# A change to a kernel

A Trainium2 kernel in raw Bass. Each change is traced through the code before it is run; then its result is given, and at the end why.

## The inputs

From the reference program:

~~~python
D_MODEL = 1024
BATCH = 1
SEQ = 512
DEPTH = 1
HEAD_DIM = 128
MIX_WIDTH = D_MODEL
GDN_WIDTH = MIX_WIDTH // 2
RET_WIDTH = MIX_WIDTH - GDN_WIDTH
GDN_HEADS = GDN_WIDTH // HEAD_DIM
RET_HEADS = RET_WIDTH // HEAD_DIM
SHORT_CONV = 4
FFN_CONV = 3
D_FF = ((8 * D_MODEL // 3 + 255) // 256) * 256
CHUNK = 64
RET_ROPE_BASE = 10000.0
EPS = 1e-6
IN_SPLITS = (GDN_WIDTH, GDN_WIDTH, GDN_WIDTH, GDN_WIDTH, GDN_HEADS, GDN_HEADS,
             RET_WIDTH, RET_WIDTH, RET_WIDTH, RET_WIDTH)
IN_COLS = 4 * GDN_WIDTH + 2 * GDN_HEADS + 4 * RET_WIDTH
DEPTH_2 = 2
HEAD_DIM_2 = 64
Q_HEADS = 8
KV_HEADS = 2
GROUP = Q_HEADS // KV_HEADS
ATTN_WIDTH = Q_HEADS * HEAD_DIM_2
KV_WIDTH = KV_HEADS * HEAD_DIM_2
WINDOW = 128
BLOCK = 128
POOL_WIDTH = D_MODEL - ATTN_WIDTH
POOL_WINDOWS = (2, 4, 8, 16)
POOL_GROUPS = len(POOL_WINDOWS)
POOL_GC = POOL_WIDTH // POOL_GROUPS
EVEN_IN = ATTN_WIDTH + 2 * KV_WIDTH + ATTN_WIDTH + POOL_WIDTH + POOL_WIDTH
CONV_WIDTH = D_MODEL
CONV_K = 31
def setup_inputs(seed=0):
    out = dict(first_inputs(seed))
    for name, value in second_inputs(seed + 1).items():
        if name != "x":
            out[name + "_2"] = value
    return out
def setup_inputs(seed=0):
    import zlib
    import numpy as np
    out = dict(_drawn_inputs(seed))
    spreads = {}
    factors = {'gdn_norm_w': 4.504, 'mlp_norm_w': 2.939, 'a_sinks_2': 3.802, 'c_ln_b_2': 4.766}
    for name, (base, spread) in spreads.items():
        noise = np.random.default_rng([zlib.crc32(name.encode()), seed]).standard_normal(out[name].shape)
        drawn = base * np.exp(spread * noise) if base else spread * noise
        out[name] = __import__('jax').numpy.asarray(drawn.astype(out[name].dtype))
    for name, factor in factors.items():
        out[name] = (out[name] * factor).astype(out[name].dtype)
    return out
~~~

## The kernel

This version passes the check below. Parts that the changes do not touch are left out, as marked.

~~~python
import math
from contextlib import ExitStack
import numpy as np
import concourse.bass as bass
from concourse import mybir
P = 128
S = 512
D = 1024
KT = D // P
NB = S // P
H = 4
GW = H * P
# ... lines 13 to 23 left out
CK = 31
# ... lines 25 to 31 left out
VECS = [("attn_norm_w", 8), ("mlp_norm_w", 8), ("final_norm_w", 8), ("pre0", 8), ("pre1", 8),
        ("post0", 8), ("post1", 8), ("pool_scale", 4), ("dw_b", 8), ("ln_g", 8), ("ln_b", 8),
        ("gdn_norm_w", 1)]
VEC_AT, _n = {}, 0
for _name, _rows in VECS:
    VEC_AT[_name] = _n
    _n += _rows
NVEC = _n
U1, U2, U3, U4, U5, U6, U7, U8 = 0, 32, 40, 84, 108, 126, 134, 158
# ... lines 41 to 54 left out
QUADS = (U1, U2, U6, U7)
POOL_SQUARES = 5
# ... lines 57 to 83 left out
def build(nc, a, const, out, x_t):
    ctx = ExitStack()
    with ctx:
# ... lines 87 to 89 left out
        def sem(name):
            return ctx.enter_context(nc.semaphore(name))
        RAW = at("raw", [P, 2, KT, 256], F32, 0)
        WH = at("w_hi", [P, 4, 4, P], F32R, 16384)
        WL = at("w_lo", [P, 4, 4, P], F32R, 24576)
        XA = at("x_a", [P, KT, 2, S], F32R, 32768)
        AR = 65536
        G = 204800
        IDENT = at("ident", [P, P], F32, G)
# ... lines 99 to 101 left out
        VEC = at("vec", [P, NVEC], F32, G + 5120)
        GCW = at("gdn_conv", [P, 4, 12], F32, G + 5120 + 352)
        MCW = at("mlp_conv", [P, 3, 44], F32, G + 5664)
        DCW = at("dw_conv", [P, CK, KT], F32, G + 6208)
# ... lines 106 to 108 left out
        ROWS = at("rows", [P, 6, P], F32, AR)
        V = at("v", [P, H, S], F32, AR + 16384)
        RV = at("ret_v", [P, H, NB, P], F32, AR + 24576)
        XTOK = at("x_tok", [P, NB, D], F32, AR + 32768)
        XT = at("x_t", [P, KT, S], F32, AR + 16384)
# ... lines 114 to 137 left out
        SC = at("scratch", [P, 4, S], F32, AR + 124960)
# ... lines 139 to 203 left out
        REST = at("x_by_token", [P, NB, D], F32, A3)
        YTOK = at("y_by_token", [P, NB, D], F32, A3 + 57344)
        WPOST = at("post_w", [P, D], F32, A3 + 75776)
        PS = ctx.enter_context(nc.psum_tensor("ps", [P, 8, S], F32))
# ... lines 208 to 212 left out
        RLN = LSQ[:, 0, :]
        raw_in = [sem("raw_in0"), sem("raw_in1")]
        w_hi, w_lo = sem("w_hi_ready"), sem("w_lo_ready")
        half_done = sem("half_done")
        bank_free = sem("bank_free")
        op_src, op_hi, op_lo = sem("op_src"), sem("op_hi"), sem("op_lo")
        sq_ready, acc_done = sem("sq_ready"), sem("acc_done")
        sqw_ready, accw_done = sem("weighted_sq_ready"), sem("weighted_acc_done")
        pre0_mean, pre0_rstd = sem("pre0_mean_ready"), sem("pre0_rstd_ready")
# ... lines 222 to 227 stand in the diff
        par_filled, par_ready = sem("par_filled"), sem("par_ready")
        ones_ready = sem("ones_ready")
        conv_ready, silu_done = sem("gdn_conv_ready"), sem("gdn_silu_done")
        ab_split, ab_filled, ab_rows = sem("ab_split"), sem("ab_filled"), sem("ab_rows")
        abt_filled, abt_ready, rcol_ready = sem("abt_filled"), sem("abt_ready"), sem("rcol_ready")
        sp_in, sp_done, gb_ready = sem("softplus_in"), sem("softplus_exp"), sem("g_beta_ready")
        sqk, ssq_filled, r4_ready = sem("kq_squares"), sem("kq_ssq_filled"), sem("kq_norm_ready")
        kq_normed, gu_ready = sem("kq_normed"), sem("gu_ready")
        gc_filled, gc_ready, lb_ready = sem("gc_filled"), sem("gc_ready"), sem("lb_ready")
# ... lines 237 to 280 left out
        def vec(name, k=0):
            c = VEC_AT[name] + k
            return VEC[:, c:c + 1]
        @block.sync
        def _(sp):
            def rows(w, r0, n, c0):
                return w[r0:r0 + n * P, bass.ds(c0, 256)].rearrange("(k p) c -> p k c", p=P)
            def free_slot(p):
                sp.wait_ge(w_lo, split_when_free(p))
            def wide_pair(p, w, r0, c0):
                for k in (0, 2):
                    sp.dma_start(RAW[:, p % 2, 2 * k:2 * k + 4, :].rearrange("p (k t) c -> p k (t c)", t=2),
                                 w[r0 + k * P:r0 + (k + 2) * P, c0:c0 + 512]
                                 .rearrange("(k p) c -> p k c", p=P)).then_inc(raw_in[p % 2], 16)
            def pair(p, slot, w, c0, r0=0, n=8):
                m = n // 2
# ... lines 297 to 326 stand in the diff
            sp.dma_start(ALD[:, 0:4], a["gdn_a_log"][0].rearrange("(a n) -> a n", a=1)
                         .broadcast_to([P, 4])).then_inc(c2_in, 16)
            sp.dma_start(ALD[:, 4:8], a["gdn_dt_bias"][0].rearrange("(a n) -> a n", a=1)
                         .broadcast_to([P, 4])).then_inc(c2_in, 16)
            sp.dma_start(MASK[:, :], const["masks"]).then_inc(c2_in, 16)
            sp.dma_start(CS[:, :, :], const["cos_sin"]).then_inc(c2_in, 16)
            sp.dma_start(DR[:, :, :], const["ret_decay"]).then_inc(c2_in, 16)
            sp.wait_ge(op_src, KT)
            sp.dma_start(x_t, XT[:, :, :]).then_inc(x_kept, 16)
# ... lines 336 to 338 left out
            for p in range(2, 16):
                free_slot(p)
                if wide(2 * p):
                    wide_pair(p, w_in, (p - 6) * 512, starts[6])
                else:
                    pair(p, p % 2, w_in, starts[p])
# ... lines 345 to 356 left out
            with sp.Fori(0, 11) as i:
                for s in range(2):
                    sp.wait_ge(w_lo, i * 8 + 4 * (U3 // 2 + s - 1))
                    pair(0, s, w_up, i * 256 + s * DFF)
            w_down = a["w_down"][0]
            with sp.Fori(0, 2) as i:
                for j in range(6):
                    sp.wait_ge(w_lo, i * 24 + 4 * (U4 // 2 + j - 1))
                    g = j % 3
                    pair(0, j % 2, w_down, i * 512 + 256 * (j // 3), r0=g * D, n=8 if g < 2 else 6)
            w5 = a["a_w_in_2"][0]
            for p in range(U5 // 2, U6 // 2):
# ... lines 369 to 378 left out
                if j == 1:
                    sp.wait_ge(half_done, 2 * U5)
                    sp.dma_start(ALI[:, :, :], const["alibi"]).then_inc(ali_in, 16)
                    sp.dma_start(PW[:, :, :], a["b_pool_w_2"][0].rearrange("g c d -> c g d")) \
                        .then_inc(ali_in, 16)
                    sp.dma_start(ITAB[:, :, :], const["inv_cnt"]).then_inc(ali_in, 16)
# ... lines 385 to 396 left out
            for p in range(U7 // 2, U7 // 2 + 8):
                free_slot(p)
                j = p - U7 // 2
                for ab in range(2):
                    sp.dma_start(RAW[:, p % 2, :, ab * P:(ab + 1) * P],
                                 w7[:, ab * D + j * P:ab * D + (j + 1) * P]
                                 .rearrange("(k p) c -> p k c", p=P)).then_inc(raw_in[p % 2], 16)
                if j == 2:
                    sp.wait_ge(op_src, 40)
                    sp.dma_start(WPOST[:, :], a["post_norm_2"][1:2, :].broadcast_to([P, D])) \
                        .then_inc(wpost_in, 16)
            for p in range(U7 // 2 + 8, U8 // 2):
                free_slot(p)
                pair(p, p % 2, w7, 2 * D + (p - U7 // 2 - 8) * 256)
# ... lines 411 to 444 left out
        def _(gp):
            def split_lo(n, later=0):
                gp.wait_ge(w_hi, later + n + 1)
                nc.gpsimd.tensor_tensor(ring_half(WL, n), raw_half(n), f32(ring_half(WH, n)), SUB) \
                    .then_inc(w_lo, 1)
            def unit(u):
                split_lo(2 * u)
                split_lo(2 * u + 1)
# ... lines 453 to 456 left out
            nc.gpsimd.memset(PAD[:, :, 0:3], 0.0).then_inc(ones_ready, 1)
            def add_squares(st, k0, k1, squares):
                if k0 == 0 and st > 0:
                    gp.wait_ge(rstd_ready, st)
                for k in range(k0, k1):
                    gp.wait_ge(sq_ready, squares_before(st) + k + 1)
                    if k == 0:
                        nc.gpsimd.tensor_copy(ACC[:, :], squares[:, 0, :]).then_inc(acc_done, 1)
                    else:
# ... lines 466 to 477 stand in the diff
            nc.gpsimd.tensor_tensor(LB[:, :, :], LOWER.unsqueeze(1).broadcast_to([P, 16, P]),
                                    BETA.unsqueeze(2).broadcast_to([P, 16, P]), MUL).then_inc(lb_ready, 1)
            unit(14)
            unit(15)
            unit(16)
            gp.wait_ge(dexp, 1)
            nc.gpsimd.tensor_tensor(T[:, :, :], T[:, :, :], UPPER.unsqueeze(1).broadcast_to([P, 16, P]),
                                    MUL).then_inc(dt_ready, 1)
            for u in range(17, U3):
                unit(u)
            with gp.Fori(0, 11) as i:
                for j in range(8):
                    split_lo(2 * U3 + j, i * 8)
            def tap_parts_made():
# ... lines 492 to 496 left out
                nc.gpsimd.tensor_copy(EYE32[:, :], IDENT[:, 0:32]).then_inc(tap_parts, 1)
                for r in range(1, 4):
                    gp.wait_ge(tap_parts, 4 + r)
                    nc.gpsimd.tensor_tensor(EYE32[:, :], EYE32[:, :], IDENT[:, 32 * r:32 * r + 32], ADD) \
                        .then_inc(tap_parts, 1)
                gp.wait_ge(tap_rounded, 1)
                nc.gpsimd.tensor_tensor(DCWL[:, 1:32, :], DCW[:, :, :], f32(DCWH[:, 1:32, :]), SUB) \
                    .then_inc(tap_parts, 1)
                gp.wait_ge(tap_parts, 9)
            def tap_weights(k):
                if k == 1:
                    gp.wait_ge(half_done, 2 * U7)
# ... lines 509 to 519 left out
            for u in range(U4, UNITS):
                split_lo(2 * u)
                split_lo(2 * u + 1)
# ... lines 523 to 532 left out
        def _(act):
# ... lines 534 to 542 left out
            def split_hi(n, i=None):
                p = unit_half(n)[0] // 2
                if n >= UNITS * 2:
                    return
                if i is None:
                    act.wait_ge(raw_in[p % 2], 16 * loads_before(p))
                    if n >= 4:
                        act.wait_ge(half_done, n - 3)
                else:
                    act.wait_ge(raw_in[p % 2], i * 32 + 16 * loads_before(p))
                    act.wait_ge(half_done, i * 8 + n - 3)
                nc.scalar.activation(ring_half(WH, n), raw_half(n), ACT.Copy).then_inc(w_hi, 1)
            def splits(u):
                if u not in QUADS and u - 1 not in QUADS:
                    split_hi(2 * u + 3)
                if u not in QUADS and u + 1 not in QUADS:
                    split_hi(2 * u + 4)
            def operand_hi(src, dst, scale):
                nc.scalar.activation(dst, src, ACT.Copy, scale=scale).then_inc(op_hi, 1)
            def square(st, k, src, dst):
                if k >= 2:
                    act.wait_ge(acc_done, squares_before(st) + k - 1)
                nc.scalar.activation(dst, src, ACT.Square).then_inc(sq_ready, 1)
            def stat(st):
                table(LN_EXP_SET)
                rstd(st)
            def rstd(st):
# ... lines 570 to 584 stand in the diff
                act.wait_ge(conv_ready, u + 1)
                d = KQ[:, u % 4, u // 4, :] if u < 8 else V[:, u - 8, :]
                nc.scalar.activation(d, d, ACT.Silu).then_inc(silu_done, 1)
            def values(c):
                act.wait_ge(tok_filled, 2 * c + 2)
                for h in range(H):
                    nc.scalar.activation(VB[:, h, :], PS[:, 5, h * P:(h + 1) * P], ACT.Copy,
                                         scale=BETA[:, 4 * c + h:4 * c + h + 1]).then_inc(tokv_ready, 1)
            def new_values(c):
# ... lines 594 to 623 left out
            def ret_operand(h):
                act.wait_ge(op_src, 8 + h + 1)
                operand_hi(RV[:, h, :, :].rearrange("p b i -> p (b i)"), XA[:, h, 0, :], 1.0)
            for u in range(U1, U2):
                if u == 15:
                    split_hi(34)
                else:
                    splits(u)
                if u == 0:
                    stat(0)
# ... lines 634 to 654 left out
                if u == 14:
# ... lines 656 to 660 left out
                    split_hi(33)
# ... lines 662 to 699 left out
                if u == 31:
                    weights_t(3)
                    act.wait_ge(half_done, 2 * U2)
# ... lines 703 to 709 left out
                    act.wait_ge(op_src, 12)
# ... lines 711 to 714 left out
            split_hi(2 * U2 + 2)
            split_hi(2 * U2 + 3)
# ... lines 717 to 721 left out
            def head_operand(h):
                act.wait_ge(op_src, 12 + h + 1)
                operand_hi(KQ[:, h, 1, :], XA[:, 4 + h, 0, :], 1.0)
            head_rstd(0)
            head_rstd(1)
            split_hi(2 * U2 + 4)
# ... lines 728 to 731 left out
            split_hi(2 * U2 + 5)
            head_operand(2)
            head_operand(3)
            def from_residual(k):
                act.wait_ge(bank_free, M2 + k + 1)
                operand_hi(RES[:, k, :], XB[:, k, 0, :], vec("mlp_norm_w", k))
# ... lines 738 to 744 left out
            split_hi(2 * U3 + 3)
            stat(1)
# ... lines 747 to 756 left out
            for j in range(4):
                if j > 0:
                    split_hi(2 * (U3 + j) + 3)
                split_hi(2 * (U3 + j) + 4)
                gate_and_product(j, 0)
            with act.Fori(0, 10) as i:
                for j in range(4):
                    split_hi(2 * (U3 + 4 + j) + 3, i)
                    split_hi(2 * (U3 + 4 + j) + 4, i)
                    gate_and_product(j, i * 2 + 2)
            def from_down(k):
                act.wait_ge(bank_free, M4 + k + 1)
                operand_hi(RES[:, k, :], XA[:, k, 0, :], vec("pre0", k))
# ... lines 770 to 772 left out
                nc.scalar.activation(SQW[:, k % 2, :], RES[:, k, :], ACT.Square, scale=vec("final_norm_w", k)) \
# ... lines 774 to 780 left out
            split_hi(2 * U5 + 1)
            from_down(KT - 2)
            split_hi(2 * U5 + 2)
            from_down(KT - 1)
            def final_rstd():
                table(LN_EXP_SET)
                act.wait_ge(stat_filled, 3)
                step(nc.scalar.activation(RFIN[:, :], PS[:, 7, :], ACT.Ln, bias=CB[:, 0:1], scale=1.0 / D))
# ... lines 789 to 801 left out
            for u in range(U5, U6):
# ... lines 803 to 826 left out
                if j == 9:
                    act.wait_ge(py_filled, 1)
                    for g in range(4):
                        nc.scalar.activation(PL[:, g, :], MX[:, g, :], ACT.Copy,
                                             scale=vec("pool_scale", g)).then_inc(py_taken, 1)
                    act.wait_ge(bank_free, M5 + 10)
                    nc.scalar.activation(GA[:, :, :], GA[:, :, :], ACT.Silu).then_inc(gate_done, 1)
                if j == 10:
                    for t in range(4):
                        act.wait_ge(op_src, 24 + t + 1)
# ... lines 837 to 841 left out
            split_hi(2 * U6 + 2)
            split_hi(2 * U6 + 3)
            act.wait_ge(bank_free, M5 + 18)
            nc.scalar.activation(GB[:, 3, :], GB[:, 3, :], ACT.Silu).then_inc(gate_done, 1)
            for g in range(4):
                act.wait_ge(op_src, 28 + g + 1)
                operand_hi(MIXF[:, 4 + g, :], XB[:, 4 + g, 0, :], 1.0)
            split_hi(2 * U6 + 4)
            split_hi(2 * U6 + 5)
            for u in range(U6, U7):
                splits(u)
                k = u - U6
                if k == 1:
                    nc.scalar.activation(DCWH[:, 1:32, :], DCW[:, :, :], ACT.Copy).then_inc(tap_rounded, 1)
# ... lines 856 to 859 left out
            act.wait_ge(half_done, 2 * U7)
            square(4, KT - 1, PS[:, (M6 + KT - 1) % 4, :], SQ3[:, 1, :])
            split_hi(2 * U7 + 2)
            rstd(4)
            split_hi(2 * U7 + 3)
            for k in range(KT):
                if k in (4, 5):
                    split_hi(2 * U7 + k)
                if k == 6:
                    split_hi(2 * U7 + 7)
                act.wait_ge(op_src, 32 + k + 1)
                operand_hi(RES[:, k, :], XA[:, k, 0, :], vec("pre1", k))
                nc.scalar.activation(SQ5[:, k, :], RES[:, k, :], ACT.Square).then_inc(sq_ready, 1)
                if k == 5:
                    split_hi(2 * U7 + 6)
# ... lines 875 to 896 left out
            def ln_tile(k):
                act.wait_ge(ln_in, k + 1)
                nc.scalar.activation(CV[:, k, :], CV[:, k, :], ACT.Silu, bias=vec("ln_b", k)).then_inc(ln_done, 1)
            def ln_operand(k):
                act.wait_ge(op_src, 40 + k + 1)
                operand_hi(CV[:, k, :], XB[:, k, 0, :], 1.0)
            for n in range(24):
                u = U7 + n
                if n >= 3:
                    split_hi(2 * u + 3)
                if n == 3:
                    stat(5)
# ... lines 909 to 914 left out
                if n >= 2:
                    split_hi(2 * u + 4)
# ... lines 917 to 929 left out
            split_hi(2 * U8 + 3)
            for k in range(3, KT + 1):
# ... lines 932 to 936 left out
                split_hi(2 * U8 + k + 1)
# ... lines 938 to 942 left out
            def square_by_token(g, b):
                if b < NB - 1:
                    act.wait_ge(y_done, 3 * g + b + 1)
                else:
                    act.wait_ge(half_done, 2 * U8 + 8 * (g + 1))
# ... lines 948 to 951 left out
            def deviation(b):
                act.wait_ge(yss_ready, b + 1)
                nc.scalar.activation(AS[:, 2, b:b + 1], AS[:, 1, b:b + 1], ACT.Sqrt, bias=CB[:, 0:1],
                                     scale=1.0 / D).then_inc(ysd_ready, 1)
# ... lines 956 to 959 left out
            for k in range(4):
                x_by_token(k)
                if k % 2 == 1:
                    split_hi(2 * U8 + 10 + k // 2)
            for b in range(NB):
                square_by_token(0, b)
            for k in range(4):
                split_hi(2 * U8 + 12 + k)
# ... lines 968 to 977 left out
        def _(dve):
# ... lines 979 to 985 left out
            def tile_done(u):
                dve.wait_ge(half_done, halves_when_done(u))
            def operand_lo(f, src, dst_lo, dst_hi, scale=1.0):
                dve.wait_ge(op_hi, f + 1)
                v.scalar_tensor_tensor(out=dst_lo, in0=src, scalar=scale, in1=f32(dst_hi), op0=MUL, op1=SUB) \
                    .then_inc(op_lo, 1)
            def accumulate(st, k, sq):
                n = squares_before(st) + k
                dve.wait_ge(sq_ready, n + 1)
                if k == 0:
                    v.tensor_copy(ACC[:, :], sq).then_inc(acc_done, 1)
                else:
                    dve.wait_ge(acc_done, n)
                    v.tensor_tensor(ACC[:, :], ACC[:, :], sq, ADD).then_inc(acc_done, 1)
            MX16 = MX.rearrange("p b (h i) -> p (b h) i", h=H)
            def lastdim(ap):
                return ap.unsqueeze(2).broadcast_to([P, 16, P])
# ... lines 1003 to 1027 stand in the diff
                x = PAD[:, u % 2, :]
                v.tensor_tensor(x[:, 3:3 + S], PS[:, u % 4, :], RSTD[:, :], MUL).then_inc(bank_free, 1)
                dve.wait_ge(bank_free, u + 1)
                step(v.tensor_scalar(d, x[:, 3:3 + S], GCW[:, 3, t:t + 1], None, MUL))
                for i in (2, 1):
                    step(v.scalar_tensor_tensor(out=d, in0=x[:, i:i + S], scalar=GCW[:, i, t:t + 1],
                                                in1=d, op0=MUL, op1=ADD))
                v.scalar_tensor_tensor(out=d, in0=x[:, 0:S], scalar=GCW[:, 0, t:t + 1], in1=d,
                                       op0=MUL, op1=ADD).then_inc(conv_ready, 1)
            SWAP = [i ^ 1 for i in range(32)]
            def rotate_tile(u):
# ... lines 1039 to 1043 left out
                v.stream_shuffle(SC[:, u % 2, :], PS[:, u % 4, :], SWAP).then_inc(bank_free, 1)
                dve.wait_ge(bank_free, u + 1)
                step(v.tensor_tensor(SC[:, u % 2, :], SC[:, u % 2, :], CS[:, 1, :], MUL))
                v.tensor_tensor(d, d, SC[:, u % 2, :], ADD).then_inc(rot_ready, 1)
            def level(l):
# ... lines 1049 to 1051 left out
                def part(bank, off):
                    return PS[:, bank, off:off + 256].rearrange("p (h b s) -> p h b s", h=H, s=s)
# ... lines 1054 to 1091 left out
            for u in range(U1, U2):
# ... lines 1093 to 1135 left out
                if u == 16:
# ... lines 1137 to 1143 left out
                    v.scalar_tensor_tensor(out=T[:, :, :], in0=T[:, :, :], scalar=-1.0,
                                           in1=IDENT[:, :].unsqueeze(1).broadcast_to([P, 16, P]),
# ... lines 1146 to 1158 left out
                elif u < 15:
                    pass
                elif u == 15:
# ... lines 1162 to 1170 left out
                elif u < 24:
# ... lines 1172 to 1181 left out
                if u == 30:
                    dve.wait_ge(rr_ready, 2)
                    for h in range(H):
# ... lines 1185 to 1188 left out
                        v.tensor_tensor(o, o, GT[:, h, :], MUL).then_inc(op_src, 1)
            for h in range(H):
                operand_lo(8 + h, RV[:, h, :, :].rearrange("p b i -> p (b i)"), XA[:, h, 1, :], XA[:, h, 0, :])
            for h in range(H + 1):
                if h < H:
                    dve.wait_ge(rr_ready, 2 + h + 1)
                    o = KQ[:, h, 1, :]
                    step(v.scalar_tensor_tensor(out=o, in0=o, scalar=vec("gdn_norm_w"), in1=RR[:, h, :],
# ... lines 1197 to 1199 left out
                    v.tensor_tensor(o, o, GT[:, 4 + h, :], MUL).then_inc(op_src, 1)
                if h >= 1:
                    operand_lo(12 + h - 1, KQ[:, h - 1, 1, :], XA[:, 3 + h, 1, :], XA[:, 3 + h, 0, :])
            def after_residual(k):
                operand_lo(16 + k, RES[:, k, :], XB[:, k, 1, :], XB[:, k, 0, :], vec("mlp_norm_w", k))
                accumulate(1, k, SQ2[:, k % 2, :])
# ... lines 1206 to 1214 left out
            dve.wait_ge(half_done, 2 * U3)
# ... lines 1216 to 1219 left out
            with dve.Fori(0, 11) as i:
                late[0] = i * PER
                for j in range(4):
                    dve.wait_ge(half_done, i * 8 + 2 * (U3 + j + 1))
# ... lines 1224 to 1226 left out
                    w = [MCW[:, q, bass.ds(t, 1)] for q in range(3)]
# ... lines 1228 to 1248 left out
            for k in range(KT):
                tile_done(U4 + 6 * (k // 2) + 4 + k % 2)
                v.tensor_tensor(RES[:, k, :], PS[:, (M4 + k) % 4, :], RES[:, k, :], ADD).then_inc(bank_free, 1)
                operand_lo(24 + k, RES[:, k, :], XA[:, k, 1, :], XA[:, k, 0, :], vec("pre0", k))
                accumulate(2, k, SQ4B[:, k % 2, :])
# ... lines 1254 to 1262 left out
            step(v.scalar_tensor_tensor(out=ACCW[:, :], in0=PS[:, 6, :], scalar=1.0 / D, in1=RFIN[:, :],
# ... lines 1264 to 1267 left out
            for k in range(KT):
                v.scalar_tensor_tensor(out=RES[:, k, :], in0=RES[:, k, :], scalar=vec("final_norm_w", k),
                                       in1=RFIN[:, :], op0=MUL, op1=MUL).then_inc(op_src, 1)
# ... lines 1271 to 1300 left out
            for u in range(U5, U6):
# ... lines 1302 to 1308 left out
                bank = PS[:, (M5 + n) % 4, :]
                dst = (QS[:, n, :] if n < 4 else KS[:, :] if n == 4 else SQ3[:, 0, :] if n == 5 else
                       GA[:, n - 6, :] if n < 10 else UPD[:, 0, 16:] if n < 14 else GB[:, n - 14, :])
                v.tensor_tensor(dst, bank, RSTD[:, :], MUL).then_inc(bank_free, 1)
# ... lines 1313 to 1315 left out
                if n == 16:
                    dve.wait_ge(ov_taken, 8)
                    dve.wait_ge(gate_done, 3)
                    for t in range(4):
                        v.tensor_tensor(MIXF[:, t, :], MIXF[:, t, :], GA[:, t, :], MUL).then_inc(op_src, 1)
                    for t in range(4):
                        operand_lo(32 + t, MIXF[:, t, :], XB[:, t, 1, :], XB[:, t, 0, :])
            dve.wait_ge(py_taken, 4)
            for g in range(5):
                if g < 4:
                    dve.wait_ge(gate_done, 4 + g)
                    v.tensor_tensor(MIXF[:, 4 + g, :], PL[:, g, :], GB[:, g, :], MUL).then_inc(op_src, 1)
                if g >= 1:
                    operand_lo(36 + g - 1, MIXF[:, 3 + g, :], XB[:, 3 + g, 1, :], XB[:, 3 + g, 0, :])
            def post(st, name, f, yt):
                dve.wait_ge(rstd_ready, st + 1)
                first = steps[0]
                def scaled_tile(k):
                    if k >= 2:
                        dve.wait_ge(op_src, 32 + k - 1)
                    v.scalar_tensor_tensor(out=yt[:, k % 2, :], in0=Y[:, k, :], scalar=vec(name, k),
# ... lines 1337 to 1339 left out
                for k in range(KT):
                    dve.wait_ge(dchain, first + k + 1)
                    v.tensor_tensor(RES[:, k, :], RES[:, k, :], yt[:, k % 2, :], ADD).then_inc(op_src, 1)
                    if k < KT - 1:
                        scaled_tile(k + 1)
                    dve.wait_ge(op_src, 32 + k + 1)
                    operand_lo(f + k, RES[:, k, :], XA[:, k, 1, :], XA[:, k, 0, :], vec("pre1", k))
            for k in range(KT):
                if k == KT - 1:
                    accumulate(4, k - 1, SQ3[:, (k - 1) % 2, :])
# ... lines 1350 to 1353 left out
                if 1 <= k < KT - 1:
                    accumulate(4, k - 1, SQ3[:, (k - 1) % 2, :])
            post(4, "post0", 40, YT)
# ... lines 1357 to 1401 left out
            def center(k):
                dve.wait_ge(dchain, steps[0])
                dve.wait_ge(cv_ready, k + 1)
                v.scalar_tensor_tensor(out=CV[:, k, :], in0=CV[:, k, :], scalar=vec("dw_b", k), in1=MEAN,
# ... lines 1406 to 1418 left out
            def ln_statistics():
                dve.wait_ge(lnsum_filled, 2)
                v.tensor_scalar(OFF, PS[:, 7, :], 1.0 / D, None, MUL).then_inc(off_ready, 1)
                dve.wait_ge(off_ready, 1)
                step(v.tensor_tensor(ACC[:, :], OFF, OFF, MUL))
                step(v.scalar_tensor_tensor(out=ACC[:, :], in0=PS[:, 6, :], scalar=1.0 / D, in1=ACC[:, :],
# ... lines 1425 to 1428 left out
            def ln_scaled(k):
                dve.wait_ge(rstd_ready, 7)
                v.scalar_tensor_tensor(out=CV[:, k, :], in0=CV[:, k, :], scalar=vec("ln_g", k),
                                       in1=RLN, op0=MUL, op1=MUL).then_inc(ln_in, 1)
            def ln_gated(k):
                dve.wait_ge(ln_done, k + 1)
                dve.wait_ge(gate_done, 7 + k + 1)
                v.tensor_tensor(CV[:, k, :], CV[:, k, :], GT3[:, k, :], MUL).then_inc(op_src, 1)
            def ln_low(k):
                dve.wait_ge(op_src, 40 + k + 1)
                operand_lo(48 + k, CV[:, k, :], XB[:, k, 1, :], XB[:, k, 0, :])
            for n in range(24):
# ... lines 1441 to 1443 left out
                if n in CONV_AFTER:
                    k = CONV_AFTER[n]
                    add_phases(k)
                    if k == 0:
                        dve.wait_ge(cv_ready, 1)
                        step(v.tensor_scalar(ACC[:, :], CV[:, 0, :], vec("dw_b", 0), None, ADD))
                    elif k == 1:
                        dve.wait_ge(cv_ready, 2)
                        v.scalar_tensor_tensor(out=ACC[:, :], in0=CV[:, 1, :], scalar=vec("dw_b", 1),
                                               in1=ACC[:, :], op0=ADD, op1=ADD).then_inc(shift_sum, 1)
                    elif k == 2:
# ... lines 1455 to 1462 left out
                    else:
# ... lines 1464 to 1466 left out
                        elif k == 4:
# ... lines 1468 to 1504 left out
            for b in range(NB + 1):
# ... lines 1506 to 1509 left out
                if b >= 1:
# ... lines 1511 to 1515 left out
                    y = YTOK[:, c, 512:D]
                    v.scalar_tensor_tensor(out=y, in0=y, scalar=AS[:, 3, c:c + 1], in1=REST[:, c, 512:D],
# ... lines 1518 to 1522 left out
        def _(pe):
            mm, tr = nc.tensor.matmul, nc.tensor.transpose
            def operand(f):
                pe.wait_ge(op_hi, f + 1)
                pe.wait_ge(op_lo, f + 1)
            def three(out, w_hi_, w_lo_, x_hi_, x_lo_, first, last):
                mm(out, w_hi_, x_hi_, start=first, stop=False)
                mm(out, w_hi_, x_lo_, start=False, stop=False)
                return mm(out, w_lo_, x_hi_, start=False, stop=last)
            def half_unit(n, out, X, k0, kn, first, last, fill=None, later=None):
                for s_ in (w_hi, w_lo):
                    pe.wait_ge(s_, n + 1 if later is None else later + (n + 1))
                for k in range(kn):
                    if fill is not None:
                        operand(8 * fill + k0 + k)
                    ins = three(out, WH[:, n % 4, k, :], WL[:, n % 4, k, :],
                                X[:, k0 + k, 0, :], X[:, k0 + k, 1, :],
                                first and k == 0, last and k == kn - 1)
                ins.then_inc(half_done, 1)
# ... lines 1542 to 1548 left out
            def four_halves(m, X, fill, k0):
                for k in range(2):
                    operand(8 * fill + k0 + k)
                    for j in range(4):
                        if k == 0:
                            if k0 == 0:
                                pe.wait_ge(bank_free, m + j - 3)
                            pe.wait_ge(w_hi, 2 * U7 + k0 + j + 1)
                            pe.wait_ge(w_lo, 2 * U7 + k0 + j + 1)
                        three(PS[:, (m + j) % 4, :], WH[:, j, k, :], WL[:, j, k, :],
                              X[:, k0 + k, 0, :], X[:, k0 + k, 1, :], k0 + k == 0, False)
                for j in range(4):
                    if k0 == 4 and j == 3:
                        pre1_stat()
                    for k in range(2, 4):
                        if j == 0:
                            operand(8 * fill + k0 + k)
                        ins = three(PS[:, (m + j) % 4, :], WH[:, j, k, :], WL[:, j, k, :],
                                    X[:, k0 + k, 0, :], X[:, k0 + k, 1, :], False, k0 + k == KT - 1)
                    ins.then_inc(half_done, 1)
            def unit(u, m, X, fill=None, later=None, mlater=None, midway=None):
                for q in QUADS:
                    if 0 <= u - q < 4:
                        if u == U7:
                            four_halves(m, X, fill, 0)
# ... lines 1574 to 1580 stand in the diff
                                half_unit(2 * q + j, PS[:, (m + j) % 4, :], X, 0, 4, True, False,
                                          fill if j == 0 else None)
                                if j == 0 and u == U2:
                                    deltanet_ssq()
                            if midway is not None:
                                stat(midway)
                        half_unit(2 * q + 4 + u - q, PS[:, m % 4, :], X, 4, 4, False, True,
                                  fill if u == q else None)
                        return
                if m >= 4:
                    pe.wait_ge(bank_free, m - 3 if mlater is None else mlater + (m - 3))
                out = PS[:, m % 4, :]
                half_unit(2 * u, out, X, 0, 4, True, False, fill, later)
                half_unit(2 * u + 1, out, X, 4, 4, False, True, fill, later)
            def wide_half(n, X, fill=None, last_of=None):
# ... lines 1596 to 1598 left out
                for s_ in (w_hi, w_lo):
                    pe.wait_ge(s_, n + 1)
                if fill is not None:
                    operand(8 * fill + k)
                w, wl = (r[:, n % 4, :, :].rearrange("p t c -> p (t c)") for r in (WH, WL))
                for b in range(NB):
# ... lines 1605 to 1607 left out
                    ins = three(PS[:, (m + b) % 4, :], xh, xl, w, wl, k == 0, k == KT - 1)
                    if k == KT - 1 and b < NB - 1 and last_of is not None:
                        ins.then_inc(last_of, 1)
                ins.then_inc(half_done, 1)
            def stat(st):
                pe.wait_ge(acc_done, squares_before(st) + 8)
                mm(PS[:, 7, :], ONES[:, :], ACC[:, :], start=True, stop=True).then_inc(stat_filled, 1)
# ... lines 1615 to 1622 left out
            def final_stats():
                stat(2)
# ... lines 1625 to 1628 left out
                for b in range(NB):
                    ins = mm(PS[:, 6, b:b + 1], RSTD[0:1, b * P:(b + 1) * P], ONES[0:1, 0:1],
                             start=True, stop=True)
                return ins
            def x_tile(k):
                if k >= 4:
                    pe.wait_ge(op_src, k - 3)
                for b in range(NB):
                    ins = tr(PS[:, 4 + k % 4, b * P:(b + 1) * P], XTOK[:, b, k * P:(k + 1) * P], IDENT[:, :])
# ... lines 1638 to 1657 stand in the diff
                if h == 0 or h == 2:
                    pe.wait_ge(rot_ready, 3 if h == 0 else 7)
                if h == 1 or h == 3:
                    pe.wait_ge(rot_ready, 4 if h == 1 else 8)
                def score(jb):
                    if 4 * h + jb >= 2:
                        pe.wait_ge(rs_ready, 4 * h + jb - 1)
                    mm(PS[:, 4 + jb % 2, 0:S - jb * P], RK[:, h % 2, jb * P:(jb + 1) * P],
                       RQ[:, h % 2, jb * P:], start=True, stop=True).then_inc(rs_filled, 1)
# ... lines 1667 to 1677 left out
            def level(l):
# ... lines 1679 to 1681 left out
                if l > 0:
                    for c in range(NB):
                        pe.wait_ge(upd_done, 4 * (l - 1) + c + 1)
                        for h in range(H):
                            ins = tr(PS[:, 4 + c, h * P:(h + 1) * P], TT[:, 4 * c + h, :], IDENT[:, :])
# ... lines 1687 to 1705 left out
            def by_token(c):
# ... lines 1707 to 1709 left out
                for j, bank in ((0, 4), (1, 5)):
                    for h in range(H):
                        src = KQ[:, h, 0, c * P:(c + 1) * P] if j == 0 else V[:, h, c * P:(c + 1) * P]
                        ins = tr(PS[:, bank, h * P:(h + 1) * P], src, IDENT[:, :])
# ... lines 1714 to 1757 left out
            for u in range(U1, U2):
                if 12 <= u < 16:
                    wide_half(2 * u, XA)
                    wide_half(2 * u + 1, XA)
                else:
                    unit(u, u, XA, fill=0 if u == 0 else None, midway=0)
                if u == 3:
                    pe.wait_ge(ab_split, 2)
                    pe.wait_ge(rstd_ready, 1)
                    for k in range(KT):
                        ins = three(PS[0:8, 7, :], ABH[:, k, :], ABL[:, k, :], XA[:, k, 0, :], XA[:, k, 1, :],
                                    k == 0, k == KT - 1)
                    ins.then_inc(ab_filled, 1)
                if u == 4:
                    pe.wait_ge(ab_rows, 1)
                    rstd_columns(1)
                    for c in range(NB):
                        ins = tr(PS[:, 7, 8 * c:8 * c + 8], AB[:, c * P:(c + 1) * P], IDENT[0:8, 0:8])
# ... lines 1776 to 1806 left out
                if u == 17:
                    pe.wait_ge(qkt_ready, 1)
                    pe.wait_ge(t2_ready, 1)
                    for a_ in range(16):
                        ins = tr(PS[:, 4 + a_ // 4, (a_ % 4) * P:(a_ % 4 + 1) * P], T[:, a_, :], IDENT[:, :])
# ... lines 1812 to 1849 left out
            for k in range(KT):
                unit(U2 + k, M2 + k, XA, fill=1 if k == 0 else None)
            unit(U3, M3, XB, fill=2)
            pe.wait_ge(rr_ready, 2 + H)
            stat(1)
# ... lines 1855 to 1861 left out
            with pe.Fori(0, 2) as i:
                for j in range(12):
# ... lines 1864 to 1871 left out
                    for hf in range(2):
                        half_unit(2 * (U4 + j) + hf, PS[:, m % 4, :], ACTS, 8 * g + kn * hf, kn,
                                  g == 0 and hf == 0, g == 2 and hf == 1, later=i * 24)
            def probs_t(j):
# ... lines 1876 to 1880 left out
                for t in range(4):
                    for w in range(1 if j < 2 else 0, 2):
                        ins = tr(PS[:, 6 + t // 2, (2 * (t % 2) + w) * P:(2 * (t % 2) + w + 1) * P],
                                 SB[:, j % 2, t, w * P:(w + 1) * P], IDENT[:, :])
# ... lines 1885 to 1904 left out
            for u in range(U5, U6):
                n = u - U5
                unit(u, M5 + n, XA, fill=3 if n == 0 else None)
# ... lines 1908 to 1910 left out
                if j == 0:
                    pe.wait_ge(bank_free, M5 + 6)
                    pe.wait_ge(rstd_ready, 4)
                    for b in range(NB):
                        ins = tr(PS[:, 7, b * P:(b + 1) * P], SQ3[:, 0, b * P:(b + 1) * P], IDENT[:, :])
# ... lines 1916 to 1963 left out
            for n in range(24):
                unit(U7 + n, m7(n), XA, fill=5 if n == 0 else None)
# ... lines 1966 to 1971 left out
            def x_by_token(k):
                if k >= 4:
                    pe.wait_ge(rest_taken, k - 3)
                for b in range(NB):
                    ins = tr(PS[:, REST_BANK[k % 4], b * P:(b + 1) * P], RES[:, k, b * P:(b + 1) * P],
                             IDENT[:, :])
# ... lines 1978 to 1989 left out
def constants():
# ... lines 1991 to 2008 left out
    return {
        "ident": np.eye(P, dtype=f),
# ... lines 2011 to 2016 left out
_INS = ["x", "attn_norm_w", "w_in", "gdn_conv_w", "gdn_a_log", "gdn_dt_bias", "gdn_norm_w", "w_out",
        "mlp_norm_w", "w_up", "mlp_conv_w", "w_down", "final_norm_w", "pre_norm_2", "post_norm_2",
        "a_w_in_2", "a_sinks_2", "b_pool_w_2", "b_pool_scale_2", "ab_w_out_2", "c_w_in_2", "c_dw_w_2",
        "c_dw_b_2", "c_ln_g_2", "c_ln_b_2", "c_w_out_2"]
def kernel(**inputs):
# ... lines 2022 to 2024 left out
    arrays, a, const = {}, {}, {}
# ... lines 2026 to 2029 left out
    for name, x in constants().items():
        arrays["const_" + name] = x
        const[name] = nc.dram_tensor("const_" + name, x.shape, F32, kind="ExternalInput").ap()
    out = nc.dram_tensor("result", (1, S, D), F32, kind="ExternalOutput").ap()
    x_t = nc.dram_tensor("x_by_feature", (P, KT, S), F32, kind="Internal").ap()
    build(nc, a, const, out, x_t)
    r = run(nc, [arrays], core_ids=[0])
    return r.results[0]["result"]
~~~

## The check

Each version is built for the chip and then run in the instruction-level simulator with its race detector on. The run must end, and the outputs must be finite and agree with the reference within bounds. A version can fail by a data race, a semaphore race, a deadlock, NaN or inf, wrong values, a read of memory that it has not written, or a refusal by the build. The simulator fills memory that was never written with NaN and refuses most reads of bytes that still belong to an earlier tile.

## Change 1, to the kernel above

~~~diff
--- before.py
+++ after.py
@@ -222,6 +222,7 @@
         stat_filled, rstd_ready = sem("stat_filled"), sem("rstd_ready")
         dchain, achain, gchain = sem("dve_step"), sem("act_step"), sem("pool_step")
         x_in, c_in, out_done = sem("x_in"), sem("const_in"), sem("out_done")
+        x_rest_in, vec_in, vec_filled = sem("x_rest_in"), sem("vec_in"), sem("vec_filled")
         c2_in, x2_in, ali_in = sem("const2_in"), sem("x2_in"), sem("alibi_in")
         x_kept, ident_in = sem("x_kept"), sem("ident_in")
         xt_filled = sem("xt_filled")
@@ -297,30 +298,12 @@
                 for k0, kn in ((0, m), (m, n - m)):
                     sp.dma_start(RAW[:, slot, k0:k0 + kn, :], rows(w, r0 + k0 * P, kn, c0)) \
                         .then_inc(raw_in[slot], 16)
+            w_in = a["w_in"][0]
             for b in range(NB):
-                sp.dma_start(XTOK[:, b, :], a["x"][0, b * P:(b + 1) * P, :]).then_inc(x_in, 16)
-            sp.dma_start(IDENT[:, :], const["ident"]).then_inc(ident_in, 16)
-            r = 0
-            srcs = {"pre0": a["pre_norm_2"][0], "pre1": a["pre_norm_2"][1],
-                    "post0": a["post_norm_2"][0], "post1": a["post_norm_2"][1],
-                    "attn_norm_w": a["attn_norm_w"][0], "mlp_norm_w": a["mlp_norm_w"][0],
-                    "final_norm_w": a["final_norm_w"], "pool_scale": a["b_pool_scale_2"][0],
-                    "dw_b": a["c_dw_b_2"][0], "ln_g": a["c_ln_g_2"][0], "ln_b": a["c_ln_b_2"][0],
-                    "gdn_norm_w": a["gdn_norm_w"][0]}
-            for name, n in VECS:
-                sp.dma_start(ROWS[r:r + n, 0, :], srcs[name].rearrange("(k p) -> k p", p=P)) \
-                    .then_inc(c_in, 16)
-                r += n
-            w_in = a["w_in"][0]
-            sp.dma_start(ROWS[0:48, 1, :], a["gdn_conv_w"][0].rearrange("i (t p) -> (i t) p", p=P)) \
-                .then_inc(c_in, 16)
-            mc = a["mlp_conv_w"][0].rearrange("i (t p) -> (i t) p", p=P)
-            dc = a["c_dw_w_2"][0, :, 0, :].rearrange("i (t p) -> (i t) p", p=P)
-            sp.dma_start(ROWS[0:66, 2, :], mc[0:66, :]).then_inc(c_in, 16)
-            sp.dma_start(ROWS[0:66, 5, :], mc[66:132, :]).then_inc(c_in, 16)
-            sp.dma_start(ROWS[0:124, 3, :], dc[0:124, :]).then_inc(c_in, 16)
-            sp.dma_start(ROWS[0:124, 4, :], dc[124:248, :]).then_inc(c_in, 16)
+                sp.dma_start(XTOK[:, b, 0:512], a["x"][0, b * P:(b + 1) * P, 0:512]).then_inc(x_in, 16)
             pair(0, 0, w_in, 512)
+            for b in range(NB):
+                sp.dma_start(XTOK[:, b, 512:D], a["x"][0, b * P:(b + 1) * P, 512:D]).then_inc(x_rest_in, 16)
             pair(1, 1, w_in, 768)
             sp.dma_start(ABR[:, :, :], w_in[:, 4 * GW:4 * GW + 8].rearrange("(k p) c -> p k c", p=P)) \
                 .then_inc(c2_in, 16)
@@ -466,12 +449,14 @@
                         gp.wait_ge(acc_done, squares_before(st) + k)
                         nc.gpsimd.tensor_tensor(ACC[:, :], ACC[:, :], squares[:, k % 2, :], ADD) \
                             .then_inc(acc_done, 1)
+            split_lo(0)
+            split_lo(1)
             add_squares(0, 0, 2, SC[:, 2:4, :])
-            split_lo(0)
+            split_lo(2)
             add_squares(0, 2, 4, SC[:, 2:4, :])
-            split_lo(1)
+            split_lo(3)
             add_squares(0, 4, POOL_SQUARES, SC[:, 2:4, :])
-            for u in range(1, 14):
+            for u in range(2, 14):
                 unit(u)
             gp.wait_ge(gb_ready, 1)
             gp.wait_ge(c2_in, 96)
@@ -570,15 +555,37 @@
                 act.wait_ge(stat_filled, st + 1)
                 step(nc.scalar.activation(RSTD[:, :], PS[:, 7, :], ACT.Ln, bias=CB[:, 0:1], scale=1.0 / D))
                 nc.scalar.activation(RSTD[:, :], RSTD[:, :], ACT.Exp, scale=-0.5).then_inc(rstd_ready, 1)
+            nc.scalar.dma_start(IDENT[:, :], const["ident"]).then_inc(ident_in, 16)
+            r = 0
+            srcs = {"pre0": a["pre_norm_2"][0], "pre1": a["pre_norm_2"][1],
+                    "post0": a["post_norm_2"][0], "post1": a["post_norm_2"][1],
+                    "attn_norm_w": a["attn_norm_w"][0], "mlp_norm_w": a["mlp_norm_w"][0],
+                    "final_norm_w": a["final_norm_w"], "pool_scale": a["b_pool_scale_2"][0],
+                    "dw_b": a["c_dw_b_2"][0], "ln_g": a["c_ln_g_2"][0], "ln_b": a["c_ln_b_2"][0],
+                    "gdn_norm_w": a["gdn_norm_w"][0]}
+            for name, n in VECS:
+                nc.scalar.dma_start(ROWS[r:r + n, 0, :], srcs[name].rearrange("(k p) -> k p", p=P)) \
+                    .then_inc(vec_in, 16)
+                r += n
+            nc.scalar.dma_start(ROWS[0:48, 1, :], a["gdn_conv_w"][0].rearrange("i (t p) -> (i t) p", p=P)) \
+                .then_inc(c_in, 16)
+            mc = a["mlp_conv_w"][0].rearrange("i (t p) -> (i t) p", p=P)
+            dc = a["c_dw_w_2"][0, :, 0, :].rearrange("i (t p) -> (i t) p", p=P)
+            nc.scalar.dma_start(ROWS[0:66, 2, :], mc[0:66, :]).then_inc(c_in, 16)
+            nc.scalar.dma_start(ROWS[0:66, 5, :], mc[66:132, :]).then_inc(c_in, 16)
+            nc.scalar.dma_start(ROWS[0:124, 3, :], dc[0:124, :]).then_inc(c_in, 16)
+            nc.scalar.dma_start(ROWS[0:124, 4, :], dc[124:248, :]).then_inc(c_in, 16)
             table(EXP_SET)
             act.wait_ge(par_ready, 1)
             act.wait_ge(ones_ready, 5)
             for k in range(KT):
                 act.wait_ge(op_src, k + 1)
                 operand_hi(XT[:, k, :], XA[:, k, 0, :], vec("attn_norm_w", k))
+                if k == 0:
+                    split_hi(0)
                 square(0, k, XT[:, k, :], SC[:, 2 + k % 2, :])
-                if k % 2 == 1:
-                    split_hi(k // 2)
+                if k in (0, 2, 4):
+                    split_hi(k // 2 + 1)
             split_hi(4)
             split_hi(5)
             def tile_silu(u):
@@ -1003,25 +1010,34 @@
             def x_tile(k):
                 dve.wait_ge(xt_filled, k + 1)
                 v.tensor_copy(XT[:, k, :], PS[:, 4 + k % 4, :]).then_inc(op_src, 1)
-            for k in range(4):
+            x_tile(0)
+            x_tile(1)
+            dve.wait_ge(vec_filled, 1)
+            v.tensor_copy(VEC[:, :], PS[:, 3, 0:NVEC]).then_inc(par_ready, 1)
+            dve.wait_ge(par_ready, 1)
+            x_tile(2)
+            def low(k):
+                dve.wait_ge(op_src, k + 1)
+                operand_lo(k, XT[:, k, :], XA[:, k, 1, :], XA[:, k, 0, :], vec("attn_norm_w", k))
+            low(0)
+            x_tile(3)
+            low(1)
+            low(2)
+            dve.wait_ge(par_filled, 1)
+            v.tensor_copy(GCW[:, :, :].rearrange("p a b -> p (a b)"), PS[:, 3, NVEC:NVEC + 48]) \
+                .then_inc(par_ready, 1)
+            v.tensor_copy(MCW[:, :, :].rearrange("p a b -> p (a b)"), PS[:, 3, NVEC + 48:NVEC + 180]) \
+                .then_inc(par_ready, 1)
+            low(3)
+            v.tensor_copy(DCW[:, :, :].rearrange("p a b -> p (a b)"), PS[:, 2, 0:248]).then_inc(par_ready, 1)
+            for k in range(4, KT):
                 x_tile(k)
-            dve.wait_ge(par_filled, 1)
-            v.tensor_copy(VEC[:, :], PS[:, 0, 0:NVEC]).then_inc(par_ready, 1)
-            v.tensor_copy(GCW[:, :, :].rearrange("p a b -> p (a b)"), PS[:, 0, NVEC:NVEC + 48]) \
-                .then_inc(par_ready, 1)
-            v.tensor_copy(MCW[:, :, :].rearrange("p a b -> p (a b)"), PS[:, 0, NVEC + 48:NVEC + 180]) \
-                .then_inc(par_ready, 1)
-            v.tensor_copy(DCW[:, :, :].rearrange("p a b -> p (a b)"), PS[:, 1, 0:248]).then_inc(par_ready, 1)
+                low(k)
+                if k >= POOL_SQUARES:
+                    accumulate(0, k, SC[:, 2 + k % 2, :])
             dve.wait_ge(par_ready, 4)
             fw, p0 = (VEC[:, VEC_AT[n]:VEC_AT[n] + KT] for n in ("final_norm_w", "pre0"))
             v.tensor_tensor(p0, p0, fw, MUL)
-            for k in range(KT):
-                if k < 4:
-                    x_tile(k + 4)
-                dve.wait_ge(op_src, k + 1)
-                operand_lo(k, XT[:, k, :], XA[:, k, 1, :], XA[:, k, 0, :], vec("attn_norm_w", k))
-                if k >= POOL_SQUARES:
-                    accumulate(0, k, SC[:, 2 + k % 2, :])
             def conv_tile(u):
                 t = {0: 4, 1: 0, 2: 8}[u // 4] + u % 4
                 d = KQ[:, u % 4, u // 4, :] if u < 8 else V[:, u - 8, :]
@@ -1574,7 +1590,10 @@
                             four_halves(m, X, fill, 4)
                         if q == U7:
                             return
-                        if u == q:
+                        if u == U1:
+                            input_quad()
+                            stat(midway)
+                        elif u == q:
                             for j in range(4):
                                 if m >= 4:
                                     pe.wait_ge(bank_free, m + j - 3)
@@ -1638,20 +1657,44 @@
                 ins.then_inc(xt_filled, 1)
             pe.wait_ge(x_in, 16 * NB)
             pe.wait_ge(ident_in, 16)
-            for k in range(4):
-                x_tile(k)
-            pe.wait_ge(c_in, 16 * 17)
             pe.wait_ge(ones_ready, 5)
-            c = 0
-            for slot, n, bank in ((0, NVEC, 0), (1, 48, 0), (2, 66, 0), (5, 66, 0), (3, 124, 1), (4, 124, 1)):
+            x_tile(0)
+            x_tile(1)
+            pe.wait_ge(vec_in, 16 * 12)
+            tr(PS[:, 3, 0:NVEC], ROWS[0:NVEC, 0, :], IDENT[0:NVEC, 0:NVEC]).then_inc(vec_filled, 1)
+            x_tile(2)
+            x_tile(3)
+            pe.wait_ge(c_in, 16 * 5)
+            pe.wait_ge(par_ready, 1)
+            c = NVEC
+            for slot, n, bank in ((1, 48, 3), (2, 66, 3), (5, 66, 3), (3, 124, 2), (4, 124, 2)):
                 if slot == 3:
                     c = 0
                 ins = tr(PS[:, bank, c:c + n], ROWS[0:n, slot, :], IDENT[0:n, 0:n])
                 c += n
             ins.then_inc(par_filled, 1)
-            for k in range(4, KT):
-                x_tile(k)
-            pe.wait_ge(par_ready, 4)
+            def input_quad():
+                for j in range(2):
+                    pe.wait_ge(w_hi, j + 1)
+                    pe.wait_ge(w_lo, j + 1)
+                for k in range(4):
+                    operand(k)
+                    for j in range(2):
+                        ins = three(PS[:, j, :], WH[:, j, k, :], WL[:, j, k, :],
+                                    XA[:, k, 0, :], XA[:, k, 1, :], k == 0, False)
+                        if k == 3:
+                            ins.then_inc(half_done, 1)
+                    if k == 1:
+                        pe.wait_ge(x_rest_in, 16 * NB)
+                        x_tile(4)
+                        x_tile(5)
+                    if k == 2:
+                        x_tile(6)
+                    if k == 3:
+                        x_tile(7)
+                pe.wait_ge(par_ready, 4)
+                for j in range(2, 4):
+                    half_unit(j, PS[:, j, :], XA, 0, 4, True, False)
             def ret_head(h):
                 if h >= 1:
                     pe.wait_ge(ro_ready, h)
~~~

### Trace

1. The diff, hunk by hunk.
- Semaphores: `x_rest_in`, `vec_in` and `vec_filled` are added.
- Sync queue: x arrives as two column halves, 0:512 on `x_in` and 512:D on `x_rest_in`, with `pair(0,...)` between them. The IDENT and ROWS loads leave this queue.
- Pool: `split_lo(0..3)` interleaves with the squares, and the unit loop now starts at 2.
- Activation: it issues the IDENT, vector (`vec_in`) and conv (`c_in`) loads. `split_hi(0..3)` moves to k = 0, 0, 2, 4.
- Vector: the copies of tiles, VEC, GCW, MCW and DCW interleave with `low(k)`. Parameter banks change from 0/1 to 3/2.
- PE: `unit(U1)` calls `input_quad()`, and x tiles 4..7 move inside it. The vector transpose is separate.

2. Do the new load counts match the waits? VECS has 12 names, and `vec_in` is waited for at 16*12. The conv loads are one gdn, two mlp and two dw, so five, against `c_in` 16*5. NB = 4 loads go on each x semaphore, against 16*NB. Every wait needs the whole total, so partial completion of several DMAs cannot satisfy it early. The counts match.

3. Are the bytes there before each read? `x_tile(0..3)` reads XTOK columns k*128 up to 512, under `x_in`. `x_tile(4..7)` reads 512:1024, after `pe.wait_ge(x_rest_in, 16 * NB)`. IDENT is read after `ident_in`. ROWS slot 0 rows 0:85 (7*8+4+24+1 = 85) are covered by the 12 loads under `vec_in`. The other slots are read at exactly 48, 66, 66, 124 and 124 rows. All transposes read written rows.

4. Parameter banks. The vector transpose writes bank 3, columns 0:85. Vector waits `vec_filled` 1, copies, and increments `par_ready` to 1. PE waits `par_ready` 1 before writing bank 3 again. Columns then run 85+48+66+66 = 265, inside 512; bank 2 gets 124+124 = 248. The read slices `NVEC:NVEC+48`, `NVEC+48:NVEC+180` and `0:248` agree. Could a matmul overwrite or collide with banks 2 or 3 while Vector reads them? `input_quad` starts with banks 0 and 1 only, and banks 2 and 3 wait for `pe.wait_ge(par_ready, 4)`, which is the DCW copy. The Trainium skill's PSUM page makes an overlap of engines in one bank and quadrant an error; that wait excludes it.

5. Tile banks 4..7. `x_tile(4)` reuses bank 4 after `op_src` 1, tile 5 bank 5 after 2, tile 6 bank 6 after 3, and tile 7 bank 7 after 4. `stat(0)` then overwrites bank 7. It waits for `acc_done` 8, whose final increment is Vector's `accumulate(0, 7)`, issued after `low(7)` waited for `op_src` 8. The tile 7 read is finished by then.

6. Interleaved accumulation groups. Each of banks 0 and 1 has its own `start` at k == 0, and the transposes between them hit banks 4..7. Clearing written-bits is per bank, so no group loses its bits. The second halves resume with `first` False in banks 0..3, as the four `(m + j) % 4` banks require.

7. Now deadlock, first trips. PE does tiles 0 and 1, the vector transpose, tiles 2 and 3, then waits `par_ready` 1. Vector does tiles 0 and 1, VEC, its own `par_ready` 1 wait, tile 2, then `low(0)` wanting `op_hi` 1. Activation needs `par_ready` 1 and `op_src` 1, both met. It emits hi 0, `split_hi(0)`, square 0, `split_hi(1)`; both splits need only pair 0's load, which waits on nothing. Pool runs `split_lo(0)` and `split_lo(1)` on `w_hi` 1 and 2, then squares 0 and 1, giving `acc_done` 2. Activation's hi 1 and square 1 need only `op_src` 2; hi 2 needs `op_src` 3, and square 2 needs `acc_done` 1. All proceed.

8. Middle trip. Vector: tile 3, `low(1)`, `low(2)` on `op_hi` 3, then `par_filled`, GCW and MCW. PE gives `par_filled` without needing any low operand. `low(3)` needs `op_hi` 4, which follows square 2 and `split_hi(2)` on pair 1's load. Then DCW, then `x_tile(4)` wanting `xt_filled` 5. Does PE reach it? `input_quad` needs `w_lo` 2, then `operand(0)` and `operand(1)` (`op_lo` 2, given by `low(1)`), then issues tiles 4 and 5. `operand(2)` and `operand(3)` precede tiles 6 and 7, and `op_lo` 4 comes before Vector waits for tile 4. No cycle appears.

9. Last trips. Activation at k = 4: `op_src` 5, hi 4, square 4 on `acc_done` 3, `split_hi(3)`. Pool: `split_lo(2)` on `w_hi` 3, squares 2 and 3, `split_lo(3)` on `w_hi` 4, square 4 on `sq_ready` 5, giving `acc_done` 5. Vector's `accumulate(0,5)` waits for `sq_ready` 6 and `acc_done` 5; square 5 needs `acc_done` 4. Square 6 needs `acc_done` 5, and square 7 needs 6, each from a preceding accumulation. Slots SC[2 + k%2] are rewritten only after k-2 is consumed. PE then needs `par_ready` 4 (already given), `w_hi`/`w_lo` 3 and 4, and `acc_done` 8. Everything drains.

10. Weight ring. Could `half_done` announce a slot too early? In `input_quad` it is incremented on the third matmul of k == 3 for j = 0, then for j = 1, the last reads of halves 0 and 1. `split_hi(4)` needs 1 and `split_hi(5)` needs 2. Halves 2 and 3 follow through `half_unit`, giving 3 and 4; the second half of unit 0 is half 4, as before. Matmuls complete in order, so the thresholds hold. Pool's loop from 2 starts at half 4, with none skipped or doubled.

11. Removed ordering. PE used to wait for `par_ready` 4 before any unit. Now Vector waits for 4 before the `p0` product and every `conv_tile`, and PE waits inside `input_quad`. The `p0` write touches the pre0 columns, while Activation's earlier reads are the attn_norm_w columns, which are distinct. ROWS may be reused by later buffers whose addresses are left out; Vector has passed `par_filled` before its first conv output.

12. Legality and names. Copy DMAs from the scalar queue are HWDGE with no cast. `input_quad` is defined before `unit(U1...)` is called, and `u == U1` is true only for u = 0, so units 1..3 skip the branch. `fill=0` still guards operands 4..7 in half 4. Other waits on `c_in` or `x_in`, the total semaphore count, and local names in left-out lines cannot be checked.

13. No printed line yields a fault. The riskiest new access is matmuls entering banks 2 and 3, where parameters were just staged; `pe.wait_ge(par_ready, 4)` closes it. The tightest cycle candidate, tiles 4..7 inside the quad, is opened by `low(0..3)` preceding `x_tile(4)` on Vector. The forecast is a pass.

Verdict before the run: it passes the check (chance of passing: 88 in 100).

### Result

The version passed the check. It also gave the right result on a Trainium2 chip.

## Why change 1 passed

A near version failed with a data race:

~~~text
PsumBankConflict: PSUM bank conflict (core 0): PE WRITE(ps) and the earlier DVE READ(ps) both use PSUM bank 3, partitions 0-31, and nothing orders them: the earlier instruction is DVE instruction #3 and engine PE is only synchronized with DVE instructions through #0.
Prior Instruction I-2644 : DVE TensorCopy wait:S[vec_filled]>=1 out=[dt.float32@vec_57_set:[[85, 128], [1, 85]]] in=[dt.float32@ps_set+1536:[[4096, 128], [1, 85]]]  update:S[par_ready]++1
[cut]
~~~

From that version to this one:

~~~diff
--- before.py
+++ after.py
@@ -1666,4 +1666,5 @@
             x_tile(3)
             pe.wait_ge(c_in, 16 * 5)
+            pe.wait_ge(par_ready, 1)
             c = NVEC
             for slot, n, bank in ((1, 48, 3), (2, 66, 3), (5, 66, 3), (3, 124, 2), (4, 124, 2)):
~~~

The tightest place is PSUM bank 3, which is used twice within a few PE instructions. PE transposes the vector rows into `PS[:, 3, 0:NVEC]`, and Vector copies them out with `.then_inc(par_ready, 1)`. PE then writes the conv parameters into the same bank, from column 85. The columns are disjoint, but the Trainium skill's PSUM page goes by bank and 32-partition quadrant: a TensorE write and a VectorE read there must not overlap.

`pe.wait_ge(par_ready, 1)` orders them. Nothing else does. `x_tile(2)` and `x_tile(3)` have no `op_src` wait, since that needs `k >= 4`, and `pe.wait_ge(c_in, 16 * 5)` follows DMAs, not Vector.

The near version lacks just that wait. Its message names the Vector copy waiting on `vec_filled`, 85 columns from `ps_set+1536` (bank 3), and a PE write to bank 3. The PE instruction itself is cut off; it is likely the slot 1 transpose, the first later write to that bank.

The wait cannot deadlock: the Vector copy needs only tiles 0 and 1 and `vec_filled`, all issued earlier on PE. The later matmuls into banks 2 and 3 sit behind `pe.wait_ge(par_ready, 4)`.

The trace in hindsight. The forecast was right. Step 4 decided it: it has PE wait for `par_ready` 1 before writing bank 3 again, the very wait that the near version lacks. The last step ranks the matmuls into banks 2 and 3 as the riskiest access. The near failure was at the earlier parameter rewrite of bank 3, which step 4 had closed. Step 11 on reuse of ROWS and step 12 on the semaphore total and other users of `c_in` and `x_in` rested on left-out lines. The pass settles those doubts for the checker, and the chip run gave the right result.

To carry over. When a change splits one batch of PSUM writes into two with a Vector copy between them, check that PE's next write to the same bank is behind a wait that covers that copy, even at disjoint columns; waits on input DMAs do not order it.
